# A change to a kernel

A Trainium2 kernel in raw Bass. Each change is traced through the code before it is run; then its result is given, and at the end why.

## The inputs

From the reference program:

~~~python
D_MODEL = 1024
BATCH = 1
SEQ = 256
DEPTH = 1
D_FF = 2816
A_HEADS = 8
A_HEAD_DIM = 64
A_WIDTH = A_HEADS * A_HEAD_DIM
MOBA_BLOCK = 256
MOBA_TOPK = 3
Q_CHUNK = 64
G_GROUPS = 8
G_CHUNK = 128
G_WIDTH = 512
G_GROUP_DIM = G_WIDTH // G_GROUPS
IN_WIDTH = 3 * A_WIDTH + 2 * G_WIDTH
N_BRANCHES = 2
EPS = 1e-6
N_META = 16
NORM_EPS = 1e-6
HG_HEADS = 8
HG_DK = D_MODEL // HG_HEADS
HG_DV = D_MODEL // HG_HEADS
HG_WIDTH = HG_HEADS * HG_DK
HG_CHUNK = 16
MLA_HEADS = 8
QK_NOPE = 128
QK_ROPE = 64
V_HEAD = 128
Q_LORA = 256
KV_LORA = 256
ROPE_THETA = 10000.0
ATTN_BLOCK = 128
FFN_HIDDEN = ((8 * D_MODEL + 3 * 256 - 1) // (3 * 256)) * 256
IN_SIZES = (HG_WIDTH, HG_WIDTH, HG_WIDTH, HG_WIDTH,
            Q_LORA, KV_LORA, QK_ROPE,
            D_MODEL, D_MODEL)
IN_COLS = sum(IN_SIZES)
_drawn_inputs = setup_inputs
def setup_inputs(seed=0):
    out = dict(first_inputs(seed))
    for name, value in second_inputs(seed + 1).items():
        if name != "x":
            out[name + "_2"] = value
    return out
def setup_inputs(seed=0):
    import zlib
    import numpy as np
    out = dict(_drawn_inputs(seed))
    spreads = {}
    factors = {'gmlp_ln_g': 6.617,
     'gmlp_ln_b': 8.0,
     'b_gate': 8.0,
     'b_gate_2': 8.0,
     'lb_logits_2': 16.969,
     'hg_norm_g_2': 26.184,
     'q_a_norm_g_2': 8.0,
     'kv_a_norm_g_2': 8.0,
     'mix_post_g_2': 3.463,
     'ffn_pre_g_2': 3.474,
     'ffn_post_g_2': 16.215}
    for name, (base, spread) in spreads.items():
        noise = np.random.default_rng([zlib.crc32(name.encode()), seed]).standard_normal(out[name].shape)
        drawn = base * np.exp(spread * noise) if base else spread * noise
        out[name] = __import__('jax').numpy.asarray(drawn.astype(out[name].dtype))
    for name, factor in factors.items():
        out[name] = (out[name] * factor).astype(out[name].dtype)
    return out
~~~

## The kernel

This version passes the check below. Parts that the changes do not touch are left out, as marked.

~~~python
from contextlib import ExitStack
import numpy as np
import concourse.bass as bass
from concourse import mybir
F32 = mybir.dt.float32
F32R = mybir.dt.float32r
ALU = mybir.AluOpType
ACT = mybir.ActivationFunctionType
AX_X = mybir.AxisListType.X
P = 128
D = 1024
DC = D // P
SEQ = 256
META = 16
L2 = SEQ + META
X_ROW = 320
X0 = META
FF = 2816
PAIRS = FF // 256
NT = SEQ // P
# ... lines 21 to 25 left out
HH, HC = 8, 16
NOPE, ROPE, VH = 128, 64, 128
# ... lines 28 to 30 left out
RING = 3
SLAB = 2048
# ... lines 33 to 41 left out
VEC = {}
_at = 0
for _name, _k in VEC_ROWS:
    VEC[_name] = _at
    _at += _k
NVEC = _at
T_MASK, T_COS, T_SIN, T_LVL = 0, L2, 2 * L2, 3 * L2
TAB = T_LVL + P // 2 * (len(LEVELS) - 1)
NEG = -1e30
def constants():
    tab = np.zeros((P, TAB), np.float32)
# ... lines 53 to 56 left out
    row = np.arange(P)
# ... lines 58 to 75 left out
gelu_done gsig_done s1_mm s1_masked s1_biased exp1_done p1_ready p1_T p1_copied pv1_mm attn_hi attn_lo
ln_stats vln_ready mixed_mm gm_ready gm_hi gm_lo merged1 merged1b half_done m_hi m_lo
""".split()
SEMS2 = """
sq2_done ss2_ready m2_summed x2_done csq_done css_ready cmean_mm cstd_ready c_ready ac_hi ac_lo kv_left swapped rope_done
# ... lines 81 to 87 stand in the diff
    with ctx:
        def sb(name, shape, dt):
            return ctx.enter_context(nc.sbuf_tensor(name, shape, dt))
        s = {}
        for name in SEMS + SEMS1 + SEMS2:
            s[name] = ctx.enter_context(nc.semaphore(name))
        slab_in = [ctx.enter_context(nc.semaphore(f"slab_in{i}")) for i in range(RING)]
        ps = ctx.enter_context(nc.psum_tensor("ps", [P, 8, 512], F32))
        stage = sb("stage", [P, RING, SLAB], F32)
        w_hi = sb("w_hi", [P, RING, SLAB], F32R)
        w_lo = sb("w_lo", [P, RING, SLAB], F32R)
        small = sb("small", [P, 96], F32)
        x_hi = sb("x_hi", [P, DC, X_ROW], F32R)[:, :, 0:L2]
        x_lo = sb("x_lo", [P, DC, X_ROW], F32R)[:, :, 0:L2]
# ... lines 102 to 105 left out
        sq = sb("sq", [P, DC, SEQ], F32)
        ar = sb("ar", [P, 17408], F32)
        tab = sb("tab", [P, TAB], F32)
        ident = sb("ident", [P, P], F32)
        vec = sb("vec", [P, NVEC], F32)
        gfp = sb("gfp", [P, DC], F32)
        lb = sb("lb", [P, 6, DC], F32)
        ones = sb("ones", [P, P], F32)
        eps = sb("eps", [P, 1], F32)
        pick = sb("pick", [P, 2 * HH - 1], F32)
        ss = sb("ss", [P, 2, L2], F32)
        std = sb("std", [P, 2, L2], F32)
        rstd = sb("rstd", [P, 2, L2], F32)
        rcol = sb("rcol", [P, 2, 8], F32)
# ... lines 120 to 156 left out
        q2, k2, f2 = view(0, HH, SEQ), view(2048, HH, L2), view(4224, HH, L2)
# ... lines 158 to 168 left out
        mg = view(0, DC, SEQ)
# ... lines 170 to 173 left out
        r_q, r_kv = sq_flat[:, 1056:1056 + SEQ], sq_flat[:, 1312:1312 + L2]
        def kv_part(v):
            return v[:].rearrange("p c t -> p (c t)")[:, 512:512 + 2 * L2].rearrange("p (c t) -> p c t", c=2)
        R2 = rstd[:, 1, :]
# ... lines 178 to 181 left out
        MLA_S = {9: 0, 11: 1, 13: 2, 15: 3}
        MLA_T = {10: 0, 12: 1, 14: 2, 16: 3}
        MLA_PV = {11: 0, 13: 1, 15: 2, 17: 3}
        E2 = 22
        def token_means():
# ... lines 187 to 192 stand in the diff
        def q_parts(v, n):
            nope, rope = 4 * NOPE, 4 * ROPE
            w = wview(v, n, 2, 768)
            if v is stage:
                w = w.rearrange("p k (h c) -> p k h c", h=4)
# ... lines 198 to 200 left out
        def wait_slab(eng, n, it):
            base = 16 * (n // RING + 1)
            eng.wait_ge(slab_in[n % RING], base if it is None else it * (16 * 2) + base)
        def up(n, it, per=6):
            return n if it is None else it * per + n
        def wview(w, n, k, width=None):
            v = w[:, n % RING, :] if width is None else w[:, n % RING, 0:k * width]
            return v.rearrange("p (k c) -> p k c", k=k)
        def mixer1_act(act, split_hi, input_hi):
# ... lines 210 to 222 left out
            def attn_hi(g):
                act.wait_ge(s["pv1_mm"], g + 1)
                nc.scalar.activation(a_hi[:, 2 * g:2 * g + 2, :].rearrange("p c t -> p (c t)"), ps[:, 4, :],
                                     ACT.Copy).then_inc(s["attn_hi"], 1)
            for i in range(26):
                if i == 21:
                    for half in range(2):
                        act.wait_ge(s["merged1b"], half + 1)
                        nc.scalar.activation(x_hi[:, 4 + 2 * half:6 + 2 * half, X0:], pair(tC[:, 512 * half:512 * half + 512]),
                                             ACT.Copy).then_inc(s["m_hi"], 1)
# ... lines 233 to 235 left out
                if i == 19:
                    act.wait_ge(s["merged1"], 1)
                    nc.scalar.activation(x_hi[:, 0:4, X0:], tA.rearrange("p (c t) -> p c t", c=4), ACT.Copy).then_inc(s["m_hi"], 1)
# ... lines 239 to 268 left out
        def mixer1_dve(dve, split_lo, seq, input_lo, residual, inverse):
            n = N_MIX1
            bc2 = rstd[:, 0, X0:].unsqueeze(1).to_broadcast([P, 2, SEQ])
            def acc(i):
                k = 6 if i == 2 else 2 * (i % 2)
                return ps[:, k:k + 2, 0:SEQ]
# ... lines 275 to 315 left out
            def merged_lo(k, c0, c1):
                src = tA if c0 == 0 else tC[:, SEQ * (c0 - 4):SEQ * (c1 - 4)]
# ... lines 318 to 332 left out
            for i in range(26):
                dve.wait_ge(s["slab_used"], n + i + 1)
                if i < 4:
                    dst = (qT, kT)[i // 2][:, 2 * (i % 2):2 * (i % 2) + 2, :]
                    nc.vector.tensor_tensor(dst, acc(i), bc2, ALU.mult).then_inc(s["evac"], 1)
                elif i < 6 or i in (8, 9):
                    dst, j = (V1, i - 4) if i < 6 else (vg, i - 8)
# ... lines 340 to 344 left out
                    nc.vector.tensor_tensor(uT[:, 2 * (i - 6):2 * (i - 5), :], acc(i), bc2, ALU.mult).then_inc(s["evac"], 1)
                elif i < 18:
                    nc.vector.tensor_tensor(gates[:, 2 * (i - 10):2 * (i - 9), :], acc(i), bc2, ALU.mult).then_inc(s["evac"], 1)
# ... lines 348 to 353 left out
                        nc.vector.tensor_tensor((tA, tB, tC)[i - 18], y, gt, ALU.mult).then_inc(s["evac"], 1)
# ... lines 355 to 399 left out
        def mixer2_act(act, split_hi, load_table):
            n = N_MIX2
            bg = vec[:, VEC["b_gate_2"]:]
            def pair_hi(p):
                act.wait_ge(s["pv2_mm"], p + 1)
                nc.scalar.activation(a_hi[:, 2 * p:2 * p + 2, :].rearrange("p c t -> p (c t)"), ps[:, 7, :],
                                     ACT.Copy).then_inc(s["mla_hi"], 1)
            for i in range(43):
                if i < 2:
                    src, sqs, dst, g = ((cq, cq_sq, a_hi[:, 0:2, :], "q_a_norm_g_2"), (ckv, ckv_sq, kv_part(a_hi), "kv_a_norm_g_2"))[i]
                    act.wait_ge(s["evac"], E2 + i + 1)
                    nc.scalar.activation(sqs, src, ACT.Square).then_inc(s["csq_done"], 1)
                    for c in range(2):
                        k = VEC[g] + c
                        nc.scalar.activation(dst[:, c, :], src[:, c, :], ACT.Copy, scale=vec[:, k:k + 1]).then_inc(s["ac_hi"], 1)
                if 35 <= i < 39:
                    j = i - 35
                    act.wait_ge(s["merged2"], j + 1)
                    nc.scalar.activation(x_hi[:, 2 * j:2 * j + 2, X0:], pair(mT[:, j % 2, :]), ACT.Copy).then_inc(s["m2_hi"], 1)
                if i >= 39:
# ... lines 420 to 430 stand in the diff
                if i in (5, 6):
                    j = i - 5
                    act.wait_ge(s["evac"], E2 + i + 1)
                    for d, r in ((0, 32), (32, 0), (64, 96), (96, 64)):
# ... lines 435 to 441 stand in the diff
                    pair_hi(MLA_PV[i])
                if i in MLA_S:
                    p = MLA_S[i]
                    for t in range(NT):
                        act.wait_ge(s["s2_biased"], 2 * p + t + 1)
# ... lines 447 to 456 left out
                if i in (3, 4, 9, 10):
                    j = i - 3 if i < 5 else i - 7
                    act.wait_ge(s["evac"], E2 + i + 1)
                    nc.scalar.activation(q2[:, 2 * j:2 * j + 2, :], q2[:, 2 * j:2 * j + 2, :], ACT.Silu).then_inc(s["silu2_done"], 1)
                if 11 <= i < 15:
                    j = i - 11
                    act.wait_ge(s["evac"], E2 + i + 1)
                    nc.scalar.activation(f2[:, 2 * j:2 * j + 2, :], f2[:, 2 * j:2 * j + 2, :], ACT.Sigmoid).then_inc(s["fsig_done"], 1)
                if 27 <= i < 31:
                    j = i - 27
                    act.wait_ge(s["evac"], E2 + i + 1)
                    nc.scalar.activation(hgs[:, 2 * j:2 * j + 2, :], hgs[:, 2 * j:2 * j + 2, :], ACT.Silu).then_inc(s["silu2_done"], 1)
                if i == 18:
                    for c in range(DC):
                        act.wait_ge(s["evac"], E2 + 15 + c // 2 + 1)
                        nc.scalar.activation(gB[:, c, :], gB[:, c, :], ACT.Sigmoid, bias=bg[:, DC + c:DC + c + 1]).then_inc(s["gsigb_done"], 1)
# ... lines 473 to 486 left out
                                   ps[0:META, 4:6, :].rearrange("p b t -> p (b t)")).then_inc(s["am_copied"], 1)
                if i == 29:
                    for b in range(2):
                        act.wait_ge(s["o_ready"], b + 1)
                        nc.scalar.activation(k2[:, 4 * b:4 * b + 4, 0:SEQ], q2[:, 4 * b:4 * b + 4, :], ACT.Square).then_inc(s["osq_done"], 1)
# ... lines 492 to 498 stand in the diff
                if i == 34:
                    for c in range(DC):
                        act.wait_ge(s["evac"], E2 + 31 + c // 2 + 1)
                        nc.scalar.activation(gA[:, c, :], gA[:, c, :], ACT.Sigmoid, bias=bg[:, c:c + 1]).then_inc(s["gsiga_done"], 1)
        def mixer2_dve(dve, split_lo, seq, inverse, input_lo):
            n = N_MIX2
            def bc(r, k):
                return r.unsqueeze(1).to_broadcast([P, k, r.shape[1]])
            def acc(i, width):
                k = 2 * (i % 2)
                return ps[:, k:k + 2, 0:width]
            def pair_scores(p):
# ... lines 511 to 515 left out
                parts = ((S2[:, :, 0:K0], ps[:, 5:7, 0:K0], bc(mask[:, P:], 2), K0), (S2[:, :, K0:], ps[:, 5:7, K0:K0 + L2], bc(mask, 2), L2))
                for t, (v, src, m, _) in enumerate(parts):
                    nc.vector.scalar_tensor_tensor(out=v, in0=src, scalar=MLA_SCALE, in1=m, op0=ALU.mult, op1=ALU.add).then_inc(s["s2_masked"], 1)
# ... lines 519 to 523 left out
                for t, (v, _, _, nk) in enumerate(parts):
# ... lines 525 to 527 left out
                    nc.vector.tensor_tensor(v, v, r.unsqueeze(2).to_broadcast([P, 2, nk]), ALU.mult).then_inc(s["p2_ready"], 1)
# ... lines 529 to 539 left out
            def level(l):
                size = LEVELS[l]
                dve.wait_ge(s["lvl_mm"], l + 1)
                if size == 0:
                    nc.vector.tensor_tensor(q2, q2, f2[:, :, X0:], ALU.mult).then_inc(s["hg_ready"], 1)
                else:
# ... lines 546 to 556 left out
                    nc.vector.tensor_tensor(o, o, fk[:, :, :, 1, 0:1].to_broadcast([P, HH, nk, size]), ALU.mult).then_inc(s["dve_chain2"], 1)
                    qv = q2.rearrange("p h (b two s) -> p h b two s", two=2, s=size)[:, :, :, 1, :]
                    nc.vector.tensor_tensor(qv, qv, fx[:, :, :, 0, 0:1].to_broadcast([P, HH, nb, size]), ALU.mult).then_inc(s["dve_chain2"], 1)
# ... lines 560 to 583 left out
            dve.wait_ge(s["mean_done"], 4)
            seq(nc.vector.tensor_scalar(std[:, 1, X0:], ps[:, 4, 0:SEQ], EPS, EPS * EPS, ALU.mult, ALU.add))
            seq(nc.vector.tensor_tensor(std[:, 1, X0:], std[:, 1, X0:], ps[:, 5, X0:L2], ALU.add))
            nc.vector.tensor_scalar(std[:, 1, 0:META], ps[:, 5, 0:META], EPS, None, ALU.add).then_inc(s["m2_summed"], 1)
# ... lines 588 to 590 left out
            for i in range(43):
                if i < 39:
                    dve.wait_ge(s["slab_used"], n + i + 1)
                if i < 2:
                    if i == 0:
                        for j, (dst, w) in enumerate(((cq, SEQ), (ckv, L2))):
                            dve.wait_ge(s["slab_used"], n + j + 1)
                            nc.vector.tensor_tensor(dst, acc(j, w), bc(R2[:, L2 - w:], 2), ALU.mult).then_inc(s["evac"], 1)
                    src, sqs, hi, lo, g, o = ((cq, cq_sq, a_hi[:, 0:2, :], a_lo[:, 0:2, :], "q_a_norm_g_2", ss[:, 0, X0:]),
# ... lines 600 to 602 left out
                    dve.wait_ge(s["evac"], E2 + i + 1)
                    for c in range(2):
                        dve.wait_ge(s["ac_hi"], 2 * i + c + 1)
                        k = VEC[g] + c
                        nc.vector.scalar_tensor_tensor(out=lo[:, c, :], in0=src[:, c, :], scalar=vec[:, k:k + 1],
                                                       in1=hi[:, c, :].bitcast(F32), op0=ALU.mult, op1=ALU.subtract).then_inc(s["ac_lo"], 1)
                elif i == 2:
# ... lines 610 to 618 stand in the diff
                    nc.vector.tensor_tensor(q_pe[:, 2 * j:2 * j + 2, :], pair(ps[:, 12 - i, :]), bc(r_q, 2), ALU.mult).then_inc(s["evac"], 1)
                elif i in (7, 8):
                    k, j = 2 * (i % 2), i - 7
                    nc.vector.tensor_scalar(V2m[0:META, 512 * j:512 * j + 512], ps[0:META, 2 - k, :], rcol[0:META, 1, 2:3], None,
                                            ALU.mult).then_inc(s["kv_left"], 1)
                    nc.vector.tensor_tensor(kn[:, 4 * j + 2:4 * j + 4, :], ps[:, 4:6, 0:L2], bc(r_kv, 2), ALU.mult).then_inc(s["kv_left"], 1)
                    for t in range(NT):
                        nc.vector.tensor_scalar(V2[:, t, 512 * j:512 * j + 512], ps[:, 6 + t, :], rcol[:, 1, 3 + t:4 + t], None,
                                                ALU.mult).then_inc(s["kv_left"], 1)
                    nc.vector.tensor_tensor(kn[:, 4 * j:4 * j + 2, :], ps[:, k:k + 2, 0:L2], bc(r_kv, 2), ALU.mult).then_inc(s["evac"], 1)
                elif 11 <= i < 15:
                    j = i - 11
                    nc.vector.tensor_tensor(f2[:, 2 * j:2 * j + 2, :], acc(i, L2), bc(R2, 2), ALU.mult).then_inc(s["evac"], 1)
                elif 15 <= i < 19:
                    j = i - 15
                    nc.vector.tensor_tensor(gB[:, 2 * j:2 * j + 2, :], acc(i, SEQ), bc(R2[:, X0:], 2), ALU.mult).then_inc(s["evac"], 1)
                elif 19 <= i < 23:
                    j = i - 19
                    nc.vector.tensor_tensor(hiT[:, 2 * j:2 * j + 2, :], acc(i, L2), bc(R2, 2), ALU.mult).then_inc(s["evac"], 1)
                elif 23 <= i < 27:
                    j = i - 23
                    dve.wait_ge(s["gsigb_done"], 2 * j + 2)
                    nc.vector.tensor_tensor(yb[:, 2 * j:2 * j + 2, :], acc(i, SEQ), gB[:, 2 * j:2 * j + 2, :], ALU.mult).then_inc(s["evac"], 1)
                elif 27 <= i < 31:
# ... lines 643 to 645 left out
                    nc.vector.tensor_tensor(hgs[:, 2 * j:2 * j + 2, :], acc(i, SEQ), bc(R2[:, X0:], 2), ALU.mult).then_inc(s["evac"], 1)
                elif 31 <= i < 35:
                    j = i - 31
                    nc.vector.tensor_tensor(gA[:, 2 * j:2 * j + 2, :], acc(i, SEQ), bc(R2[:, X0:], 2), ALU.mult).then_inc(s["evac"], 1)
                elif 35 <= i < 39:
                    j = i - 35
                    dve.wait_ge(s["gsiga_done"], 2 * j + 2)
                    if j >= 2:
                        dve.wait_ge(s["m2_lo"], j - 1)
                    m = pair(mT[:, j % 2, :])
                    nc.vector.tensor_tensor(m, acc(i, SEQ), gA[:, 2 * j:2 * j + 2, :], ALU.mult).then_inc(s["evac"], 1)
                    dve.wait_ge(s["evac"], E2 + i + 1)
                    nc.vector.tensor_tensor(m, m, yb[:, 2 * j:2 * j + 2, :], ALU.add).then_inc(s["merged2"], 1)
                    dve.wait_ge(s["merged2"], j + 1)
                    dve.wait_ge(s["m2_hi"], j + 1)
                    nc.vector.tensor_tensor(x_lo[:, 2 * j:2 * j + 2, X0:], m, x_hi[:, 2 * j:2 * j + 2, X0:].bitcast(F32),
                                            ALU.subtract).then_inc(s["m2_lo"], 1)
                if i == 4:
                    for k, (dst, src) in enumerate(((r_q, r_q), (r_kv, r_kv), (rcol[:, 1, 2:5], rcol[:, 0, 2:5]))):
                        dve.wait_ge(s["cstd_ready"], k + 1)
                        nc.vector.reciprocal(dst, src).then_inc(s["c_ready"], 1)
# ... lines 667 to 681 left out
                    level(LSLOT[i])
                if i == 29:
                    for b in range(2):
                        dve.wait_ge(s["o_mm"], 2 * b + 2)
                        nc.vector.tensor_copy(q2[:, 4 * b:4 * b + 4, :], ps[:, 4 + 2 * b:6 + 2 * b, :].rearrange("p b (h t) -> p (b h) t", h=2)).then_inc(s["o_ready"], 1)
# ... lines 687 to 702 stand in the diff
                                                a_hi[:, 4 * b:4 * b + 4, :].bitcast(F32), ALU.subtract).then_inc(s["o_lo"], 1)
            inverse(8, rcol[:, 1, 0:2], rcol[:, 0, 0:2])
            dve.wait_ge(s["spread"], 1)
            r, g = ps[:, 0, 0:SEQ], vec[:, VEC["ffn_pre_g_2"]:]
            dve.wait_ge(s["mg_done"], 8)
            dve.wait_ge(s["x2_done"], 2 * DC)
            for b in range(4):
                v, hb = mg[:, 2 * b:2 * b + 2, :], h[:, 2 * b:2 * b + 2, :]
                if b == 0:
                    for c in range(2):
                        nc.vector.tensor_tensor(mg[:, c, :], mg[:, c, :], r, ALU.mult).then_inc(s["mg_scaled"], 1)
                        dve.wait_ge(s["mg_scaled"], c + 1)
                        nc.vector.tensor_tensor(h[:, c, :], h[:, c, :], mg[:, c, :], ALU.add).then_inc(s[("h_first", "h_new")[c]], 1)
                    input_lo(0, g, 32, (a_hi, a_lo), chunks=(0,))
                    continue
                nc.vector.tensor_tensor(v, v, bc(r, 2), ALU.mult).then_inc(s["mg_scaled"], 1)
                if b == 1:
                    input_lo(0, g, 32, (a_hi, a_lo), chunks=(1,))
                dve.wait_ge(s["mg_scaled"], b + 2)
# ... lines 722 to 728 left out
        def _(sp):
            xs = a["x"][0].rearrange("(i p) d -> p i d", p=P)
            w0 = a["ffn1_w_gate"][0].rearrange("(k p) c -> p k c", p=P)[:, :, 0:256]
            for half in range(2):
                c, k = slice(512 * half, 512 * half + 512), slice(4 * half, 4 * half + 4)
                sp.dma_start(x_tok[:, :, c], xs[:, :, c]).then_inc(s[f"x_loaded{half}"], 16)
                done = slab_in[0] if half else s["slab0_in"]
                sp.dma_start(wview(stage, 0, DC)[:, k, :], w0[:, k, :]).then_inc(done, 16)
            def load(n, src, dst=None, it=None):
                if n >= RING or it is not None:
                    sp.wait_ge(s["lo_ready"], up(max(n - RING + 1, 1), it))
                if dst is None:
                    dst = wview(stage, n, src.shape[1])
                sp.dma_start(dst, src).then_inc(slab_in[n % RING], 16)
# ... lines 743 to 799 left out
        def _(pool):
# ... lines 801 to 828 left out
            for half in range(2):
                src = a["gmlp_b_s"].rearrange("l (c two) i -> l two c i", two=2)[:, half]
# ... lines 831 to 876 left out
        def _(act):
# ... lines 878 to 909 left out
            def root(mean, src, dst=std[:, 0, X0:], loaded=False):
                if not loaded:
                    load_table(ACT.Sqrt)
                act.wait_ge(s["mean_done"], mean)
                nc.scalar.activation(dst, src, ACT.Sqrt, bias=eps[:]).then_inc(s["std_ready"], 1)
            def ffn(f, lookahead=True):
# ... lines 916 to 923 left out
                def hidden(J, m, it=None, pf=True):
                    act.wait_ge(s["hidden"], up(J + 1, it, 2))
                    if not (f == 0 and J < 2 and it is None):
                        act.wait_ge(s["slab_used"], up(m - 1, it))
                    nc.scalar.activation(hidden_part(f, 0, J), pair(hid), ACT.Copy).then_inc(s["hid_hi_done"], 1)
# ... lines 929 to 934 left out
                nc.scalar.activation(ps[:, 4:8, :].rearrange("p b c -> p (b c)"), ones[:, 0:1].to_broadcast([P, 4 * 512]),
                                     ACT.Copy, scale=0.0).then_inc(s["y_zeroed"], 1)
# ... lines 937 to 953 left out
            for b in range(4):
                if b in (0, 2):
                    act.wait_ge(s["slab0_in"] if b == 0 else slab_in[0], 16)
                    w = slice(SLAB // 4 * b, SLAB // 4 * b + SLAB // 2)
                    nc.scalar.activation(w_hi[:, 0, w], stage[:, 0, w], ACT.Copy).then_inc(s["hi0_ready" if b == 0 else "hi_ready"], 1)
# ... lines 959 to 975 left out
            for b in range(4):
                input_hi(x_hi[:, :, X0:], gfp, 12, [b])
                for c in (2 * b, 2 * b + 1):
                    op = nc.scalar.activation(sq2[:, c, :], h[:, c, :], ACT.Square, scale=fg[:, c:c + 1])
                op.then_inc(s["sq2_done"], 1)
            split_hi(N_MIX2 + 2)
            split_hi(N_MIX2 + 3)
            load_table(ACT.Sqrt)
            act.wait_ge(s["m2_summed"], 1)
# ... lines 985 to 991 stand in the diff
                nc.scalar.activation(a_hi[:, c, :], h[:, c, :], ACT.Copy, scale=g[:, c:c + 1]).then_inc(s["xhi_done"], 1)
            squares(0)
            input_hi(a_hi, g, 16, (1, 2, 3))
            split_hi(N_FFN[2] + 2)
            root(6, ps[:, 2, 0:SEQ])
            load_table(ACT.Silu)
            ffn(2, lookahead=False)
            for i in range(NT):
# ... lines 1000 to 1002 left out
            for b in range(4):
                if b < 3:
                    act.wait_ge(s["y_bank"], 6 + b + 1)
                else:
                    load_table(ACT.Sqrt)
                    act.wait_ge(s["slab_used"], N_ALL)
                nc.scalar.activation(sq[:, 2 * b:2 * b + 2, :].rearrange("p c t -> p (c t)"), ps[:, 4 + b, :],
                                     ACT.Square).then_inc(s["ysq_done"], 1)
                for c in range(2):
                    nc.scalar.activation(yg[:, 2 * b + c, :], ps[:, 4 + b, SEQ * c:SEQ * c + SEQ], ACT.Copy,
                                         scale=pg[:, 2 * b + c:2 * b + c + 1]).then_inc(s["yg_done"], 1)
            root(7, token_means(), rcol[:, 0, 0:2], loaded=True)
        @block.vector
        def _(dve):
# ... lines 1017 to 1037 left out
            def input_lo(b, g, base, dst=(x_hi[:, :, X0:], x_lo[:, :, X0:]), chunks=(0, 1)):
                for c in (2 * b + j for j in chunks):
                    dve.wait_ge(s["xhi_done"], base + c + 1)
                    nc.vector.scalar_tensor_tensor(out=dst[1][:, c, :], in0=h[:, c, :], scalar=g[:, c:c + 1],
                                                   in1=dst[0][:, c, :].bitcast(F32), op0=ALU.mult,
                                                   op1=ALU.subtract).then_inc(s["xlo_done"], 1)
            def inverse(k, dst=rstd[:, 0, X0:], src=std[:, 0, X0:]):
                dve.wait_ge(s["std_ready"], k)
                nc.vector.reciprocal(dst, src).then_inc(s["rstd_ready"], 1)
# ... lines 1047 to 1116 left out
            def spatial_weights_and_meta():
# ... lines 1118 to 1131 left out
                nc.vector.tensor_copy(x_hi[:, :, 0:META], meta[:, 0]).then_inc(s["meta_hi"], 1)
# ... lines 1133 to 1136 left out
            nc.vector.tensor_copy(vec[:], ps[:, 0, 0:NVEC]).then_inc(s["vec_ready"], 1)
# ... lines 1138 to 1165 left out
            nc.vector.tensor_tensor(gfp[:], vec[:, VEC["final_norm"]:VEC["final_norm"] + DC],
                                    vec[:, VEC["mix_pre_g_2"]:VEC["mix_pre_g_2"] + DC], ALU.mult).then_inc(s["gfp_ready"], 1)
# ... lines 1168 to 1180 left out
            for i in range(NT):
                for b in range(2):
                    dve.wait_ge(s["yg_T"], 1)
                    o = out_tok[:, i, 512 * b:512 * b + 512]
                    nc.vector.scalar_tensor_tensor(out=o, in0=ps[:, 2 * i + b, :], scalar=rcol[:, 1, i:i + 1], in1=o,
                                                   op0=ALU.mult, op1=ALU.add).then_inc(s["out_copied"], 1)
        @block.tensor
        def _(pe):
            def products(o, wh, wl, xh, xl, start, stop, skip=False):
                nc.tensor.matmul(o, wl, xh, start=start, stop=False, skip_group_check=skip)
                nc.tensor.matmul(o, wh, xl, start=False, stop=False, skip_group_check=skip)
# ... lines 1192 to 1198 stand in the diff
                    slab_ready(n, it)
                wh, wl = wview(w_hi, n, DC), wview(w_lo, n, DC)
                if parts_base is not None:
                    for k in range(DC):
                        if n == 0 and k == 4:
                            slab_ready(n)
                        pe.wait_ge(s[parts], parts_base + counts[k])
                        for c in range(2):
                            last = products(outs[c], wh[:, k, P * c:P * c + P], wl[:, k, P * c:P * c + P],
                                            src[0][:, k, :], src[1][:, k, :], k == 0, k == DC - 1, skip=True)
                    last.then_inc(s["slab_used"], 1)
                    return
                for c in range(2):
# ... lines 1212 to 1217 stand in the diff
                    slab_ready(n + j)
                    wh, wl = wview(w_hi, n + j, DC), wview(w_lo, n + j, DC)
                    for k in ks:
                        pe.wait_ge(s["xlo_done"], base + k + 1)
                        for c in range(2):
                            last = products(outs[j][c], wh[:, k, P * c:P * c + P], wl[:, k, P * c:P * c + P],
# ... lines 1224 to 1228 left out
                part(0, (DC - 2, DC - 1)).then_inc(s["slab_used"], 1)
                mean()
                part(1, (DC - 2, DC - 1)).then_inc(s["slab_used"], 1)
            def down_slab(f, n, J, last_one=False, it=None):
                slab_ready(n, it)
                pe.wait_ge(s["hid_lo_done"], up(J + 1, it, 2))
                wh, wl = wview(w_hi, n, 2), wview(w_lo, n, 2)
# ... lines 1236 to 1243 left out
                last.then_inc(s["slab_used"], 1)
            def halves(bank):
                return [ps[:, bank, 0:SEQ], ps[:, bank, SEQ:2 * SEQ]]
            def mean_mm(k, o, width=SEQ):
                pe.wait_ge(s["ss_ready"], k)
# ... lines 1249 to 1254 left out
            def spatial_weights_and_meta():
# ... lines 1256 to 1260 left out
                for c in range(DC):
                    last = nc.tensor.transpose(ps[:, 6, META * c:META * c + META], meta_tok[0:META, P * c:P * c + P], ident[0:META, 0:META])
                last.then_inc(s["meta_T"], 1)
            def late_mean(k, squares_done, o):
                pe.wait_ge(s["ss_ready"], k)
                nc.tensor.matmul(o, ones[:], ss[:, 0, X0:], start=True, stop=False)
# ... lines 1267 to 1272 stand in the diff
                for i in range(NT):
                    for j, v in enumerate((ss[:, 0, X0:], sq[:, DC - 2, :], sq[:, DC - 1, :])):
                        last = nc.tensor.matmul(ps[:, 4, SEQ + 2 * i:SEQ + 2 * i + 2], v[:, P * i:P * i + P], ones[:, 0:2],
                                                start=j == 0, stop=j == 2)
                last.then_inc(s["mean_done"], 1)
            def ffn(f, base, norm, rec):
                n, J0 = N_FFN[f], PAIRS * f
                def gate(J, m, it=None, first=False):
                    if J >= 1:
                        pe.wait_ge(s["gate_scaled"], up(max(J - 1, 1), it, 2))
                    outs = [ps[:, 0, 0:SEQ], ps[:, 1, 0:SEQ]] if first else halves(J % 2)
# ... lines 1284 to 1288 left out
                if f == 0:
# ... lines 1290 to 1293 left out
                    pe.wait_ge(s["std_ready"], rec)
                    pe.wait_ge(s["gate_scaled"], J0 + 1)
                else:
                    first_slabs(n, [[ps[:, 4 + 2 * j, 0:SEQ], ps[:, 5 + 2 * j, 0:SEQ]] for j in range(2)], [ffn_input(f)] * 2, base,
                                lambda: mean_mm(norm, ps[:, 2 + J0 % 2, 0:SEQ]).then_inc(s["mean_done"], 1))
                with pe.Fori(0, (PAIRS - 1) // 2) as it:
                    for b in range(2):
                        J = J0 + 1 + b
# ... lines 1302 to 1309 left out
            def token_slab(n, outs):
                slab_ready(n)
                wh, wl = wview(w_hi, n, DC), wview(w_lo, n, DC)
# ... lines 1313 to 1317 left out
                last.then_inc(s["slab_used"], 1)
            def branch_slab(n, c0, banks, nk=4, parts=None):
                slab_ready(n)
                wh, wl = wview(w_hi, n, nk), wview(w_lo, n, nk)
# ... lines 1322 to 1326 left out
                last.then_inc(s["slab_used"], 1)
            def mixer1():
# ... lines 1329 to 1369 left out
                for i in range(2, 26):
# ... lines 1371 to 1373 left out
                    outs = [ps[:, k, 0:SEQ], ps[:, k + 1, 0:SEQ]]
# ... lines 1375 to 1403 left out
            def mixer2():
                n = N_MIX2
                xs, xf = (x_hi[:, :, X0:], x_lo[:, :, X0:]), (x_hi, x_lo)
                def one_chunk_slab(n, o):
                    slab_ready(n)
                    wh, wl = wview(w_hi, n, DC, P), wview(w_lo, n, DC, P)
# ... lines 1410 to 1412 left out
                def q_slab(n, banks, rope_bank):
                    slab_ready(n)
                    wh, wl = wview(w_hi, n, 2, 768), wview(w_lo, n, 2, 768)
# ... lines 1416 to 1425 left out
                def kv_slab(n, banks, spare, i):
                    slab_ready(n)
                    wh, wl = wview(w_hi, n, 2), wview(w_lo, n, 2)
# ... lines 1429 to 1436 left out
                    if i == 7:
                        pe.wait_ge(s["evac"], E2 + 7)
                    else:
                        pe.wait_ge(s["evac"], E2 + 8)
# ... lines 1441 to 1445 left out
                    last.then_inc(s["slab_used"], 1)
                def scores(p):
                    for hh in range(2):
                        hd, r = 2 * p + hh, ROPE * hh
# ... lines 1450 to 1473 left out
                def level(l):
# ... lines 1475 to 1484 left out
                    for hd in range(HH):
                        for t in range(NT):
                            o = ps[:, 4 + hd // 2, SEQ * (hd % 2) + P * t:SEQ * (hd % 2) + P * t + P]
                            q = q2[:, hd, P * t:P * t + P]
                            if size:
# ... lines 1490 to 1495 stand in the diff
                        last = nc.tensor.transpose(ps[0:META, hd // 4, P * (hd % 4):P * (hd % 4) + P], hiT[:, hd, 0:META], ident[:])
                    last.then_inc(s["vm_T"], 1)
                    pe.wait_ge(s["lvl_done"], 20)
                    for t in range(NT):
                        for hd in range(HH):
                            last = nc.tensor.transpose(ps[:, 4 + 2 * t + hd // 4, P * (hd % 4):P * (hd % 4) + P],
                                                       hiT[:, hd, X0 + P * t:X0 + P * t + P], ident[:])
# ... lines 1503 to 1517 left out
                def recurrence_out():
                    pe.wait_ge(s["am_copied"], 1)
                    for hd in range(HH):
# ... lines 1521 to 1523 left out
                        nc.tensor.matmul(o[:, P:], V2[:, 1, v:v + P], AT[:, hd, 2, :], start=False, stop=False)
                        last = nc.tensor.matmul(o, V2m[0:META, v:v + P], Am[0:META, hd, :], start=False, stop=True)
                        if hd % 2:
                            last.then_inc(s["o_mm"], 1)
                def means():
                    pe.wait_ge(s["ss_ready"], 4)
                    pe.wait_ge(s["ss2_ready"], 1)
                    nc.tensor.matmul(ps[:, 4, 0:SEQ], ones[:], ss[:, 0, X0:], start=True, stop=True)
# ... lines 1532 to 1542 stand in the diff
                        one_chunk_slab(n + i, ps[:, 7, 0:L2])
                    elif i in (5, 6):
                        if i == 5:
                            pe.wait_ge(s["ac_lo"], 4)
                        else:
                            pe.wait_ge(s["cstd_ready"], 3)
                        q_slab(n + i, k, 12 - i)
                    elif i in (7, 8):
                        kv_slab(n + i, k, 2 - k, i)
                    elif i < 39:
                        if i == 23:
                            pe.wait_ge(s["mla_lo"], 4)
                        if i == 24:
                            pe.wait_ge(s["vm_copied"], 1)
# ... lines 1557 to 1571 stand in the diff
                    if i in MLA_T:
                        turn_probs(MLA_T[i])
                    if i in MLA_PV:
                        attend(MLA_PV[i])
                    if i in MLA_S:
                        p = MLA_S[i]
                        if p == 0:
                            pe.wait_ge(s["evac"], E2 + 9)
# ... lines 1580 to 1593 left out
                        recurrence_out()
                    if i == 30:
                        for hd in range(HH):
                            if hd % 4 == 0:
                                pe.wait_ge(s["osq_done"], hd // 4 + 1)
# ... lines 1599 to 1616 stand in the diff
            for c in range(DC):
                pe.wait_ge(s[f"x_loaded{c // 4}"], 16)
                for i in range(NT):
                    last = nc.tensor.transpose(ps[:, 4 + c // 2, SEQ * (c % 2) + P * i:SEQ * (c % 2) + P * i + P],
                                               x_tok[:, i, P * c:P * c + P], ident[:])
# ... lines 1622 to 1668 left out
~~~

## The check

Each version is built for the chip and then run in the instruction-level simulator with its race detector on. The run must end, and the outputs must be finite and agree with the reference within bounds. A version can fail by a data race, a semaphore race, a deadlock, NaN or inf, wrong values, a read of memory that it has not written, or a refusal by the build. The simulator fills memory that was never written with NaN and refuses most reads of bytes that still belong to an earlier tile. The race detector takes semaphore waits and drains, with what follows from them, as order. Queue order serves between TensorE's matmuls and transposes, except in the row-tile case below; on another engine it does not order a compute instruction's write after an earlier compute instruction's read, whatever the distance. It also counts as data races, when nothing orders them, two engines on one PSUM bank and 32-partition quadrant, reads included; two matmuls from different row tiles of one tiling mode into one bank and quadrant; and two Pool instructions in which different Q7 cores both read or both write the same 16 partitions, the cores being counted from each operand's start partition. A wait on an engine's compute instruction covers its earlier compute instructions. Most reads of SBUF or PSUM bytes last written under another tensor's name are refused, padding included.

## Change 1, to the kernel above

~~~diff
--- before.py
+++ after.py
@@ -81,7 +81,7 @@
 s2_mm s2_masked s2_biased exp2_done p2_ready p2_T p2_copied pv2_mm mla_hi mla_lo
 silu2_done fsig_done f_ready at_zero hg_ready lvl_mm lvl_done vT vm_T v_copied vm_copied cross_mm cross_copied
 am_mm am_copied o_mm o_ready osq_done osum_mm ostd_done orec_ready obc_mm o_final o_hi o_lo
-gsigb_done gsiga_done merged2 m2_hi m2_lo mg_done msq_done mg_scaled spread h_first
+gsigb_done gsiga_done merged2 m2_hi m2_lo mg_done msq_done out_first mg_scaled spread h_first
 """.split()
 def program(nc, a, vec_d, id_d, tab_d, out):
     ctx = ExitStack()
@@ -187,6 +187,8 @@
             return ps[:, 4, SEQ:SEQ + 4].rearrange("p (i two) -> p i two", two=2)[:, :, 0]
         def mixer_out(j):
             return ps[:, 4:6, 0:SEQ] if j == 0 else ps[:, (6, 7, 3)[j - 1], :].rearrange("p (c t) -> p c t", c=2)
+        def mixer2_out(j):
+            return ps[:, 2:4, 0:SEQ] if j == 3 else mixer_out(j)
         def slab_words(n):
             i = n - N_MIX2
             return 1536 if i in (5, 6) else SLAB
@@ -420,11 +422,21 @@
                     j = i - 39
                     if j == 3:
                         load_table(ACT.Sqrt)
+                        for c in range(2):
+                            if c == 0:
+                                act.wait_ge(s["out_first"], 1)
+                            else:
+                                act.wait_ge(s["slab_used"], n + i + 1)
+                            nc.scalar.activation(sq[:, 6 + c, :], mixer2_out(j)[:, c, :], ACT.Square).then_inc(s["msq_done"], 1)
+                            k = VEC["mix_post_g_2"] + 6 + c
+                            nc.scalar.activation(mg[:, 6 + c, :], mixer2_out(j)[:, c, :], ACT.Copy,
+                                                 scale=vec[:, k:k + 1]).then_inc(s["mg_done"], 1)
+                        continue
                     act.wait_ge(s["slab_used"], n + i + 1)
-                    nc.scalar.activation(sq[:, 2 * j:2 * j + 2, :], mixer_out(j), ACT.Square).then_inc(s["msq_done"], 1)
+                    nc.scalar.activation(sq[:, 2 * j:2 * j + 2, :], mixer2_out(j), ACT.Square).then_inc(s["msq_done"], 1)
                     for c in range(2):
                         k = VEC["mix_post_g_2"] + 2 * j + c
-                        nc.scalar.activation(mg[:, 2 * j + c, :], mixer_out(j)[:, c, :], ACT.Copy,
+                        nc.scalar.activation(mg[:, 2 * j + c, :], mixer2_out(j)[:, c, :], ACT.Copy,
                                              scale=vec[:, k:k + 1]).then_inc(s["mg_done"], 1)
                 if 0 < i < 42:
                     split_hi(n + i + 3)
@@ -435,7 +447,7 @@
                         nc.scalar.copy(q_sw[d:d + 32, 2 * j:2 * j + 2, :], q_pe[r:r + 32, 2 * j:2 * j + 2, :]).then_inc(s["swapped"], 1)
                 if i == 3:
                     act.wait_ge(s["cmean_mm"], 1)
-                    for dst, src in ((r_q, ps[:, 4, 0:SEQ]), (r_kv, ps[:, 5, 0:L2]),
+                    for dst, src in ((r_q, ps[:, 2, 0:SEQ]), (r_kv, ps[:, 3, 0:L2]),
                                      (rcol[:, 0, 2:5], ps[:, 6, 0:6].rearrange("p (t two) -> p t two", two=2)[:, :, 0])):
                         nc.scalar.activation(dst, src, ACT.Sqrt, scale=float(D // QL), bias=eps[:]).then_inc(s["cstd_ready"], 1)
                 if i in MLA_PV:
@@ -492,7 +504,7 @@
                 if i == 30:
                     act.wait_ge(s["osum_mm"], 1)
                     nc.scalar.activation(std[0:HH, 1, 0:SEQ], ps[0:HH, 4, 0:SEQ], ACT.Sqrt, bias=eps[0:HH]).then_inc(s["ostd_done"], 1)
-                if i == 31:
+                if i == 32:
                     for b in range(2):
                         act.wait_ge(s["o_final"], b + 1)
                         nc.scalar.activation(a_hi[:, 4 * b:4 * b + 4, :], q2[:, 4 * b:4 * b + 4, :], ACT.Copy).then_inc(s["o_hi"], 1)
@@ -610,9 +622,10 @@
                     nc.vector.tensor_tensor(k_pe, ps[:, 7, 0:L2], R2, ALU.mult).then_inc(s["evac"], 1)
                 elif i in (3, 4, 9, 10):
                     j = i - 3 if i < 5 else i - 7
-                    nc.vector.tensor_tensor(q2[:, 2 * j:2 * j + 2, :], acc(i, SEQ), bc(R2[:, X0:], 2), ALU.mult).then_inc(s["evac"], 1)
+                    q = ps[:, 4:6, 0:SEQ] if i == 3 else acc(i, SEQ)
+                    nc.vector.tensor_tensor(q2[:, 2 * j:2 * j + 2, :], q, bc(R2[:, X0:], 2), ALU.mult).then_inc(s["evac"], 1)
                 elif i in (5, 6):
-                    k, j = 2 * (i % 2), i - 5
+                    k, j = (4, 0)[i - 5], i - 5
                     dve.wait_ge(s["c_ready"], 3)
                     nc.vector.tensor_tensor(qn[:, 4 * j:4 * j + 4, :], ps[:, k:k + 2, :].rearrange("p b (h t) -> p (b h) t", h=2),
                                             bc(r_q, 4), ALU.mult)
@@ -687,16 +700,16 @@
                 if i == 30:
                     dve.wait_ge(s["ostd_done"], 1)
                     nc.vector.reciprocal(std[0:HH, 0, 0:SEQ], std[0:HH, 1, 0:SEQ]).then_inc(s["orec_ready"], 1)
-                if i == 31:
-                    dve.wait_ge(s["obc_mm"], 1)
+                if i == 32:
                     dve.wait_ge(s["silu2_done"], 8)
                     k = VEC["hg_norm_g_2"]
                     for b in range(2):
+                        dve.wait_ge(s["obc_mm"], b + 1)
                         o = q2[:, 4 * b:4 * b + 4, :]
                         seq(nc.vector.tensor_tensor(o, o, ps[:, 4 + 2 * b:6 + 2 * b, :].rearrange("p b (h t) -> p (b h) t", h=2), ALU.mult))
                         nc.vector.scalar_tensor_tensor(out=o, in0=o, scalar=vec[:, k:k + 1], in1=hgs[:, 4 * b:4 * b + 4, :],
                                                        op0=ALU.mult, op1=ALU.mult).then_inc(s["o_final"], 1)
-                if i == 31:
+                if i == 32:
                     for b in range(2):
                         dve.wait_ge(s["o_hi"], b + 1)
                         nc.vector.tensor_tensor(a_lo[:, 4 * b:4 * b + 4, :], q2[:, 4 * b:4 * b + 4, :],
@@ -985,7 +998,7 @@
             nc.scalar.activation(std[:, 1, :], std[:, 1, :], ACT.Sqrt).then_inc(s["std_ready"], 1)
             root(4, ps[:, 4, 0:SEQ])
             mixer2_act(act, split_hi, load_table)
-            root(5, token_means(), rcol[:, 0, 0:2], loaded=True)
+            root(5, ps[:, 4:6, SEQ], rcol[:, 0, 0:2], loaded=True)
             g = vec[:, VEC["ffn_pre_g_2"]:]
             for c in range(2):
                 act.wait_ge(s[("h_first", "h_new")[c]], (1, 17)[c])
@@ -1192,7 +1205,7 @@
                 return nc.tensor.matmul(o, wh, xh, start=False, stop=stop, skip_group_check=skip)
             def slab_ready(n, it=None):
                 pe.wait_ge(s["lo_ready"], up(n + 1, it))
-            def feature_slab(n, outs, src=(x_hi[:, :, X0:], x_lo[:, :, X0:]), it=None, parts_base=None, parts="xlo_done", counts=range(1, DC + 1)):
+            def feature_slab(n, outs, src=(x_hi[:, :, X0:], x_lo[:, :, X0:]), it=None, parts_base=None, parts="xlo_done", counts=range(1, DC + 1), first_done=None):
                 if n == 0:
                     pe.wait_ge(s["lo0_ready"], 1)
                 else:
@@ -1212,6 +1225,8 @@
                     for k in range(DC):
                         last = products(outs[c], wh[:, k, P * c:P * c + P], wl[:, k, P * c:P * c + P],
                                         src[0][:, k, :], src[1][:, k, :], k == 0, k == DC - 1)
+                    if first_done is not None and c == 0:
+                        last.then_inc(s[first_done], 1)
                 last.then_inc(s["slab_used"], 1)
             def first_slabs(n, outs, srcs, base, mean):
                 def part(j, ks):
@@ -1267,6 +1282,9 @@
                 pe.wait_ge(s[squares_done], 4)
                 nc.tensor.matmul(o, ones[:], sq[:, DC - 2, :], start=False, stop=False)
                 nc.tensor.matmul(o, ones[:], sq[:, DC - 1, :], start=False, stop=True).then_inc(s["mean_done"], 1)
+            def keep_busy(bank, count):
+                for _ in range(count):
+                    nc.tensor.matmul(ps[:, bank, 0:SEQ], ones[:], tab[:, T_COS:T_COS + SEQ], start=True, stop=True)
             def token_sums(k, squares_done):
                 pe.wait_ge(s["ss_ready"], k)
                 pe.wait_ge(s[squares_done], 4)
@@ -1490,6 +1508,22 @@
                                 o, q = (v.rearrange("p (b two s) -> p b two s", two=2, s=size)[:, :, 1, :] for v in (o, q))
                             last = nc.tensor.matmul(o, k2[:, hd, X0 + P * t:X0 + P * t + P], q, start=True, stop=True)
                     last.then_inc(s["lvl_mm"], 1)
+                def spread_slab(n, outs):
+                    slab_ready(n)
+                    pe.wait_ge(s["orec_ready"], 1)
+                    pe.wait_ge(s["o_ready"], 2)
+                    wh, wl = wview(w_hi, n, DC), wview(w_lo, n, DC)
+                    for c in range(2):
+                        for k in range(DC):
+                            last = products(outs[c], wh[:, k, P * c:P * c + P], wl[:, k, P * c:P * c + P],
+                                            xs[0][:, k, :], xs[1][:, k, :], k == 0, k == DC - 1)
+                            if k % 2 == 0:
+                                hd = 4 * c + k // 2
+                                row = nc.tensor.matmul(ps[:, 4 + hd // 2, SEQ * (hd % 2):SEQ * (hd % 2) + SEQ],
+                                                       ident[0:HH, hd:hd + 1].to_broadcast([HH, P]), std[0:HH, 0, 0:SEQ], start=True, stop=True)
+                                if hd % 4 == 3:
+                                    row.then_inc(s["obc_mm"], 1)
+                    last.then_inc(s["slab_used"], 1)
                 def turn_v():
                     pe.wait_ge(s["evac"], E2 + 23)
                     for hd in range(HH):
@@ -1532,11 +1566,16 @@
                     nc.tensor.matmul(ps[:, 5, 0:L2], ones[:], ss[:, 1, :], start=True, stop=True).then_inc(s["mean_done"], 1)
                 first_slabs(n, [[ps[:, 0, 0:SEQ], ps[:, 1, 0:SEQ]], [ps[:, 2, 0:L2], ps[:, 3, 0:L2]]], [xs, xf], 24, means)
                 for i in range(2, 43):
-                    if 3 <= i < 39:
+                    if i == 3:
+                        pe.wait_ge(s["m2_summed"], 1)
+                        pe.wait_ge(s["std_ready"], 7)
+                    elif i == 4:
+                        pe.wait_ge(s["evac"], E2 + 1)
+                    elif 5 <= i < 39:
                         pe.wait_ge(s["evac"], E2 + i - 1)
                     if i == 9:
                         pe.wait_ge(s["kv_left"], 5)
-                    k = 2 * (i % 2)
+                    k = 4 if i in (3, 5) else 2 * (i % 2)
                     if i in FULL:
                         feature_slab(n + i, [ps[:, k, 0:L2], ps[:, k + 1, 0:L2]], xf)
                     elif i == 2:
@@ -1557,15 +1596,19 @@
                         if i == 35:
                             pe.wait_ge(s["o_lo"], 2)
                         src = (a_hi, a_lo) if 23 <= i < 27 or i >= 35 else xs
-                        feature_slab(n + i, [ps[:, k, 0:SEQ], ps[:, k + 1, 0:SEQ]], src)
+                        if i == 32:
+                            spread_slab(n + i, [ps[:, k, 0:SEQ], ps[:, k + 1, 0:SEQ]])
+                        else:
+                            feature_slab(n + i, [ps[:, k, 0:SEQ], ps[:, k + 1, 0:SEQ]], src)
                     else:
-                        o = mixer_out(i - 39)
-                        feature_slab(n + i, [o[:, 0, :], o[:, 1, :]], parts_base=0 if i == 39 else None, parts="m2_lo", counts=(1, 1, 2, 2, 3, 3, 4, 4))
+                        o = mixer2_out(i - 39)
+                        feature_slab(n + i, [o[:, 0, :], o[:, 1, :]], parts_base=0 if i == 39 else None, parts="m2_lo", counts=(1, 1, 2, 2, 3, 3, 4, 4),
+                                     first_done="out_first" if i == 42 else None)
                     if i == 3:
+                        pe.wait_ge(s["evac"], E2 + 2)
                         pe.wait_ge(s["css_ready"], 2)
-                        pe.wait_ge(s["std_ready"], 7)
-                        nc.tensor.matmul(ps[:, 4, 0:SEQ], ones[:], ss[:, 0, X0:], start=True, stop=True)
-                        nc.tensor.matmul(ps[:, 5, 0:L2], ones[:], ss[:, 1, :], start=True, stop=True)
+                        nc.tensor.matmul(ps[:, 2, 0:SEQ], ones[:], ss[:, 0, X0:], start=True, stop=True)
+                        nc.tensor.matmul(ps[:, 3, 0:L2], ones[:], ss[:, 1, :], start=True, stop=True)
                         for j, t in enumerate(TILES):
                             last = nc.tensor.matmul(ps[:, 6, 2 * j:2 * j + 2], ss[:, 1, t:t + P], ones[:, 0:2], start=True, stop=True)
                         last.then_inc(s["cmean_mm"], 1)
@@ -1599,18 +1642,21 @@
                             last = nc.tensor.matmul(ps[0:HH, 4, 0:SEQ], pick[:, HH - 1 - hd:2 * HH - 1 - hd], k2[:, hd, 0:SEQ],
                                                     start=hd == 0, stop=hd == HH - 1)
                         last.then_inc(s["osum_mm"], 1)
-                    if i == 31:
-                        pe.wait_ge(s["orec_ready"], 1)
-                        pe.wait_ge(s["o_ready"], 2)
-                        for hd in range(HH):
-                            last = nc.tensor.matmul(ps[:, 4 + hd // 2, SEQ * (hd % 2):SEQ * (hd % 2) + SEQ],
-                                                    ident[0:HH, hd:hd + 1].to_broadcast([HH, P]), std[0:HH, 0, 0:SEQ], start=True, stop=True)
-                        last.then_inc(s["obc_mm"], 1)
-                token_sums(5, "msq_done")
+                pe.wait_ge(s["ss_ready"], 5)
+                pe.wait_ge(s["msq_done"], 4)
+                for j, v in enumerate((ss[:, 0, X0:], sq[:, DC - 2, :], sq[:, DC - 1, :])):
+                    if j == 2:
+                        pe.wait_ge(s["msq_done"], 5)
+                    for t in range(NT):
+                        last = nc.tensor.matmul(ps[:, 4 + t, SEQ:SEQ + 2], v[:, P * t:P * t + P], ones[:, 0:2],
+                                                start=j == 0, stop=j == 2)
+                last.then_inc(s["mean_done"], 1)
+                keep_busy(1, 2)
                 pe.wait_ge(s["rstd_ready"], 8)
                 for i in range(NT):
                     last = nc.tensor.matmul(ps[:, 0, P * i:P * i + P], rcol[:, 1, i:i + 1].to_broadcast([P, P]), ident[:], start=True, stop=True)
                 last.then_inc(s["spread"], 1)
+                keep_busy(1, 7)
             pe.wait_ge(s["id_loaded"], 16)
             pe.wait_ge(s["vec_loaded"], 16)
             nc.tensor.transpose(ps[:, 0, 0:NVEC], vrows[0:NVEC, :], ident[0:NVEC, 0:NVEC]).then_inc(s["vec_T"], 1)
~~~

### Trace

1. The hunks in order.
 - SEMS2: adds `out_first`.
 - `mixer2_out`: j=3 moves to banks 2 and 3; j=0..2 keep banks 4:6, 6, 7.
 - ACT i=42: works per chunk; `msq_done` ends at 5; `continue` added.
 - ACT i=3: the means are read from banks 2, 3, 6.
 - ACT `o_hi`: moves from i=31 to 32.
 - DVE: i=3 reads banks 4:6; i=5 reads 4:6, i=6 reads 0:2.
 - DVE `o_final` and `o_lo`: move to i=32, with `obc_mm` counted to 2.
 - `root(5, ...)`: reads `ps[:, 4:6, SEQ]`.
 - PE: `first_done`, `keep_busy` and `spread_slab` added; waits for i=3, 4 changed; banks k=4 for i=3, 5; means to banks 2, 3; i=31 block removed; token sums inlined into banks 4, 5; `keep_busy(1, 2)` and `keep_busy(1, 7)` added.

2. PE i=3 writes banks 4, 5, which hold the means from `first_slabs`. Do all their readers finish first? DVE reads bank 4 in two steps and ends with the read of bank 5 that increments `m2_summed`; PE waits for it. ACT reads bank 4 in `root(4, ps[:, 4, 0:SEQ])`. Since `inverse(8, ...)` serves `root(5)`, root(4) raises `std_ready` to 7, and PE waits for 7. Both readers are covered. For a cycle: ACT issues `split_hi(N_MIX2 + 3)` and both square roots before entering `mixer2_act`, and they depend only on `first_slabs`, so waiting earlier on PE blocks nothing they need.

3. Evac numbering: cq gives E2+1, ckv E2+2, i=2 E2+3, i=3 E2+4, i=4 E2+5, i=5 E2+6, i=6 E2+7.
 - i=4 has k=0 and waits E2+1, which frees banks 0, 1 from cq.
 - The means after slab 3 write banks 2, 3 after `evac` E2+2, which frees them from ckv. Bank 6 is used as before.
 - i=5 has k=4 and waits E2+4, the DVE read of i=3 from `ps[:, 4:6, 0:SEQ]`. Its rope bank is 7, last read at E2+3.
 - i=6 has k=0 and waits E2+5, the read of i=4. It also waits `cstd_ready` 3, so ACT has left banks 2, 3 and 6.
 - i=7 has k=2; banks 2, 3 are free by that same earlier wait on PE.

4. Does `kv_slab` at i=7 overrun i=5 in banks 4, 5? DVE later reads `ps[:, 4:6, 0:L2]` from them, so PE writes them here. The wait at the top of i=7 is E2+6, raised by the q_pe operation that follows the qn read of banks 4:6 on DVE, so the qn read is covered. The spare bank is 2-k=0, where i=6 sits; `pe.wait_ge(s["evac"], E2 + 7)` is the wait inside, and i=6 was already in bank 0 before the change. The body's order is left out, but no bank reached before that wait is newly occupied without the top wait. From i=8 to i=41, the slabs' banks are as before.

5. Reader indices: DVE uses `(4, 0)[i - 5]`, equal to PE's k for i=5, 6. i=4 uses `acc`, k=0; i=9, 10 use `acc`, k=2, 0. ACT's sources 2, 3, 6 equal the matmul outputs, and the operand widths are unchanged. `c_ready` still follows evac of i=4 on DVE, and its source needs only `cmean_mm` from PE i=3, so DVE i=5 is not blocked in a ring.

6. `spread_slab`, i=32, k=0: products accumulate in banks 0 and 1. Row matmuls run at k=0, 2, 4, 6: c=0 gives hd 0..3 (banks 4, 4, 5, 5), c=1 gives hd 4..7 (6, 6, 7, 7). `obc_mm` rises at hd=3 and hd=7. Does a row's start=True break the open products group? It clears bits only in its own bank, and the Trainium skill's PSUM page bounds the clear to the bank and quadrants written. Two rows in one bank use disjoint columns and do not accumulate, so they survive. Rows contract over 8 partitions, products over 128, but they never share a bank at once.

7. Are banks 4 to 7 free at that point? PE waits `o_ready` 2 (DVE copied banks 4:8) and `orec_ready` 1, which follows ACT's read of the sums in bank 4. DVE then reads after `slab_used` n+33 and `obc_mm` b+1; at b=0 banks 4, 5 are finished. DVE's rewrite of q2 follows its own copy through `o_ready`, PE, `obc_mm`, and ACT's squares of q2 precede `osum_mm`. Closed.

8. Deadlock at i=32? DVE raises both `o_final` before it waits on `o_hi`; ACT passes `split_hi(n + 35)` and then waits `o_final`. The slab for PE i=32 was split at ACT i=29, and `silu2_done` 8 comes from ACT i=30. PE consumes `o_lo` only at i=35. ACT's `gsiga` at i=34 waits, for its chunks 4 to 7, for evac that DVE gives after i=32 closes. No ring forms. a_hi's last prior readers, slabs 23 to 26, are long ordered by the evac chain.

9. i=42 writes banks 2, 3. Their last readers are the evac of i=37; slab 39 waited `m2_lo` up to 4, which follows evac of i=38 on DVE. `out_first` rises on the final c=0 matmul, so bank 2 is complete while PE fills bank 3: different banks. ACT's c=1 waits `slab_used` n+43. The `continue` skips only branches whose ranges exclude 42. `mg_done` still totals 8.

10. Final sums: `msq_done` is 3 after j=0..2, 4 for sq chunk 6, 5 for chunk 7. PE waits 4 before j=0, and ACT's reads of banks 4, 5 (j=0) are earlier on ACT. At j=2 it waits 5. Each t has its own bank, so interleaving the groups cannot clear each other's bits. The Pool partial sum behind `ss_ready` 5 is left out; the old code already paired it with chunks 6 and 7 read separately. `ps[:, 4:6, SEQ]` is [P, 2], matching both column-256 results and rcol's two columns; `mean_done` rises once as before.

11. `keep_busy` writes bank 1, columns 0:256. Its last reader, DVE at i=38, is covered by `m2_lo` 4. DVE's concurrent read of the spread is in bank 0. Operands ones and tab are both F32; tab cos was consumed in rope before PE's attention. Its load lines are left out, but the order runs through those consumers. Nothing reads the product before a later start=True. In ffn(2), bank 2 is written only after `xlo_done`, behind DVE's `mg_done` 8 wait, so ACT has left banks 2 and 3.

12. No fault was found. The riskiest new access is PE's i=3 write into banks 4 and 5, closed by `pe.wait_ge(s["m2_summed"], 1)` with `pe.wait_ge(s["std_ready"], 7)`. What remains is left-out code such as `kv_slab`'s order and the tab load. The forecast is a pass.

Verdict before the run: it passes the check (chance of passing: 86 in 100).

### Result

The version passed the check. It also gave the right result on a Trainium2 chip.

## Why change 1 passed

A near version failed with a data race:

~~~text
PsumBankConflict: PSUM bank conflict (core 0): Activation READ(ps) and the earlier PE WRITE(ps) both use PSUM bank 3, partitions 0-31, and nothing orders them: the earlier instruction is PE instruction #6846 and engine Activation is only synchronized with PE instructions through #6827.
Prior Instruction I-7552 :  PE Matmult out=[dt.float32@ps_set+1792:[[4096, 128], [1, 256]]] in=[dt.float32r@x_hi_set+1936:[[2560, 128], [1, 256]], dt.float32r@w_lo_set+5760:[[6144, 128], [1, 128]]] start_tensor_calc=False stop_tensor_calc=False tile_size=(128, 128) tile_position=(0, 0) 
[cut]
~~~

From that version to this one:

~~~diff
--- before.py
+++ after.py
@@ -188,4 +188,6 @@
         def mixer_out(j):
             return ps[:, 4:6, 0:SEQ] if j == 0 else ps[:, (6, 7, 3)[j - 1], :].rearrange("p (c t) -> p c t", c=2)
+        def mixer2_out(j):
+            return ps[:, 2:4, 0:SEQ] if j == 3 else mixer_out(j)
         def slab_words(n):
             i = n - N_MIX2
@@ -426,14 +428,14 @@
                             else:
                                 act.wait_ge(s["slab_used"], n + i + 1)
-                            nc.scalar.activation(sq[:, 6 + c, :], mixer_out(j)[:, c, :], ACT.Square).then_inc(s["msq_done"], 1)
+                            nc.scalar.activation(sq[:, 6 + c, :], mixer2_out(j)[:, c, :], ACT.Square).then_inc(s["msq_done"], 1)
                             k = VEC["mix_post_g_2"] + 6 + c
-                            nc.scalar.activation(mg[:, 6 + c, :], mixer_out(j)[:, c, :], ACT.Copy,
+                            nc.scalar.activation(mg[:, 6 + c, :], mixer2_out(j)[:, c, :], ACT.Copy,
                                                  scale=vec[:, k:k + 1]).then_inc(s["mg_done"], 1)
                         continue
                     act.wait_ge(s["slab_used"], n + i + 1)
-                    nc.scalar.activation(sq[:, 2 * j:2 * j + 2, :], mixer_out(j), ACT.Square).then_inc(s["msq_done"], 1)
+                    nc.scalar.activation(sq[:, 2 * j:2 * j + 2, :], mixer2_out(j), ACT.Square).then_inc(s["msq_done"], 1)
                     for c in range(2):
                         k = VEC["mix_post_g_2"] + 2 * j + c
-                        nc.scalar.activation(mg[:, 2 * j + c, :], mixer_out(j)[:, c, :], ACT.Copy,
+                        nc.scalar.activation(mg[:, 2 * j + c, :], mixer2_out(j)[:, c, :], ACT.Copy,
                                              scale=vec[:, k:k + 1]).then_inc(s["mg_done"], 1)
                 if 0 < i < 42:
@@ -1600,5 +1602,5 @@
                             feature_slab(n + i, [ps[:, k, 0:SEQ], ps[:, k + 1, 0:SEQ]], src)
                     else:
-                        o = mixer_out(i - 39)
+                        o = mixer2_out(i - 39)
                         feature_slab(n + i, [o[:, 0, :], o[:, 1, :]], parts_base=0 if i == 39 else None, parts="m2_lo", counts=(1, 1, 2, 2, 3, 3, 4, 4),
                                      first_done="out_first" if i == 42 else None)
~~~

The weakest place is slab i=42: ACT starts on chunk 0 at `act.wait_ge(s["out_first"], 1)` while PE still accumulates chunk 1. The line that keeps this right is `return ps[:, 2:4, 0:SEQ] if j == 3 else mixer_out(j)`: chunk 0 is complete in bank 2, and PE is in bank 3.

The near version used `mixer_out(3)`, which puts both chunks in bank 3. Its message shows this. The output offset 1792 is 3*512 + 256, the second half of bank 3. The operand offsets are 1936 = 6*320 + 16 and 5760 = 2*2048 + 6*256 + 128, so the write is chunk 1 at k=6. That `wl, xh` product is matmul 3*6 + 1 = 19 of chunk 1, and 6846 - 6827 = 19, so #6827 is the last chunk 0 matmul, which raises `out_first`. The ACT instruction is not named; the chunk 0 Square or Copy is likely.

The deciding rule is the check's bank and quadrant rule, given by the message; disjoint columns do not help. The skill page on PSUM reports the same collision measured on trn2. The near version on a chip: not run.

Banks 2 and 3 are free by then: slab 39 has waited for `m2_lo` 4, behind the evacuations of i=37 and i=38.

The trace in hindsight. The forecast was right. Step 9 decided it: chunk 0 complete in bank 2 "while PE fills bank 3: different banks", which is exactly what the near version lacked.

Step 2 is false in "DVE reads bank 4 in two steps": printed DVE code reads bank 4 once (`ps[:, 4, 0:SEQ]`) and bank 5 twice (`X0:L2`, `0:META`). Its conclusion stands, because the `m2_summed` increment is on the last of the three.

Steps 4, 10 and 11 rested partly on left-out lines: the body of `kv_slab`, the partial sum behind `ss_ready` 5, and the load and earlier uses of `tab`. The pass settles those doubts for the simulator, and the chip run gave the right result.

To carry over. When a slab's first output chunk is handed to another engine before its second chunk is finished, check that the two chunks lie in different PSUM banks, since disjoint columns of one bank and quadrant still conflict.
